# A change to a kernel

A Trainium2 kernel in Tile. Each change is traced through the code before it is run; then its result is given, and at the end why.

## The inputs

From the reference program:

~~~python
D_MODEL = 1024
BATCH = 1
SEQ = 512
DEPTH = 2
GRID_W = 64
CTX_LEN = 256
HEAD_DIM = 64
ROPE_BASE = 10000.0
EPS = 1e-6
NEG_INF = -1e30
Q_BLOCK = 128
NA_HEADS = 8
NA_WIN_R = 8
NA_WIN_C = 16
NA_QCB = 16
NA_KCB = 32
NA_WIDTH = NA_HEADS * HEAD_DIM
NA_SCALE = HEAD_DIM ** -0.5
MLA_HEADS = 8
MLA_Q_LORA = 384
MLA_KV_LORA = 256
MLA_NOPE = 64
MLA_ROPE = 32
MLA_V = 64
MLA_QK = MLA_NOPE + MLA_ROPE
MLA_WIDTH = MLA_HEADS * MLA_V
MLA_SCALE = MLA_QK ** -0.5
DIFF_HEADS = 4
DIFF_D = 64
DIFF_V = 2 * DIFF_D
DIFF_QK_WIDTH = DIFF_HEADS * 2 * DIFF_D
DIFF_WIDTH = DIFF_HEADS * DIFF_V
DIFF_SCALE = DIFF_D ** -0.5
N_BRANCH = 3
BRANCH_WIDTH = 512
IN_SPLITS = (NA_WIDTH, NA_WIDTH, NA_WIDTH,
             MLA_Q_LORA, MLA_KV_LORA, MLA_ROPE,
             DIFF_QK_WIDTH, DIFF_QK_WIDTH, DIFF_WIDTH,
             N_BRANCH * BRANCH_WIDTH, N_BRANCH * D_MODEL)
D_IN = sum(IN_SPLITS)
kernel_name = "hybrid_natten_mla_diffattn_prefix_dit"
~~~

The reference program's inputs, by name, type and shape:

~~~text
x: float32 [1, 512, 1024]
c: float32 [1, 1024]
ctx: float32 [1, 256, 1024]
c_ctx: float32 [1024]
norm_g: float32 [2, 1024]
w_ada: float32 [2, 1024, 3072]
b_ada: float32 [2, 3072]
w_in: float32 [2, 1024, 8352]
na_rpb: float32 [2, 8, 15, 31]
na_q_g: float32 [2, 64]
na_k_g: float32 [2, 64]
mla_cq_g: float32 [2, 384]
mla_ckv_g: float32 [2, 256]
w_uq: float32 [2, 384, 768]
w_ukv: float32 [2, 256, 1024]
mla_q_g: float32 [2, 96]
mla_k_g: float32 [2, 96]
diff_q_g: float32 [2, 64]
diff_k_g: float32 [2, 64]
diff_lq1: float32 [2, 64]
diff_lk1: float32 [2, 64]
diff_lq2: float32 [2, 64]
diff_lk2: float32 [2, 64]
diff_subln_g: float32 [2, 128]
w_br: float32 [2, 3, 512, 1024]
w_out: float32 [2, 1024, 1024]
~~~

## The kernel

This version passes the check below. Parts that the changes do not touch are left out, as marked.

~~~python
import math
from contextlib import ExitStack
import concourse.bass as bass
import concourse.tile as tile
from concourse import mybir
F32 = mybir.dt.float32
F32R = mybir.dt.float32r
AF = mybir.ActivationFunctionType
ALU = mybir.AluOpType
AX = mybir.AxisListType
P = 128
D = 1024
KT = 8
SEQ = 512
CTX = 256
NTOK = CTX + SEQ
NT = NTOK // P
DEPTH = 2
EPS = 1e-6
NA_SCALE = 64 ** -0.5
MLA_SCALE = 96 ** -0.5
DIFF_SCALE = 64 ** -0.5
# ... lines 23 to 30 stand in the diff
C_N = 258
# ... lines 32 to 38 stand in the diff
    return ap.bitcast(F32)
class Mixer:
    def __init__(self, ctx, tc, io):
        self.tc, self.nc, self.io = tc, tc.nc, io
        nc = self.nc
        self.cpool = ctx.enter_context(tc.tile_pool(name="cpool", bufs=1))
        self.lpool = ctx.enter_context(tc.tile_pool(name="lpool", bufs=2))
        self.wpool = ctx.enter_context(tc.tile_pool(name="wpool", bufs=1))
        self.ps = ctx.enter_context(tc.tile_pool(name="ps", bufs=1, space=bass.MemoryType.PSUM))
# ... lines 48 to 53 stand in the diff
        self.ident = c[:, C_ID:C_ID + P]
        self.ones = c[:, C_ONE:C_ONE + P]
        self.nhalf = self.cpool.tile([P, 16], F32, name="nhalf")
        nc.gpsimd.memset(self.nhalf, -0.5)
        self.x1 = self.dram.tile([SEQ, D], F32, name="x1")
    def n(self, s):
        self.uid += 1
        return f"{s}_{self.uid}"
    def sc(self):
# ... lines 63 to 69 stand in the diff
        return self.ps.tile([P, 512], F32, tag="pj", bufs=self.NPJ, name=self.n("pj"))
    def mm3(self, out, a, b, first, last):
        mm = self.nc.tensor.matmul
        mm(out, a[0], b[0], start=first, stop=False)
        mm(out, a[0], b[1], start=False, stop=False)
        mm(out, a[1], b[0], start=False, stop=last)
    def split(self, hi, lo, src, he="a", le=None):
        nc = self.nc
        if he == "a":
            nc.scalar.copy(hi, src)
        elif he == "v":
            nc.vector.tensor_copy(hi, src)
        else:
            nc.gpsimd.tensor_scalar(hi, src, 1.0, 0.0, ALU.mult, ALU.add)
        (nc.gpsimd if le == "g" else nc.vector).tensor_tensor(lo, src, f(hi), ALU.subtract)
    def gsplit(self, hi, lo, src, g):
        self.nc.scalar.activation(hi, src, AF.Copy, scale=g)
        self.nc.vector.scalar_tensor_tensor(lo, src, g, f(hi), ALU.mult, ALU.subtract)
    def unit(self, src, shape, gain=None, pool=None):
        nc = self.nc
        a, b = shape
        m = a * b
        st = self.wpool.tile([P, 768], F32, tag="ws", bufs=3, name=self.n("ws"))
        nc.sync.dma_start(st[:, :m], src.rearrange("p a b -> p (a b)"))
        w = self.wpool.tile([P, 2, 768], F32R, tag="w", bufs=5, name=self.n("w"))
        if gain is not None:
            for i in range(a):
                sl = slice(i * b, (i + 1) * b)
                nc.scalar.activation(w[:, 0, sl], st[:, sl], AF.Copy, scale=gain[:, i:i + 1])
# ... lines 99 to 105 stand in the diff
        out = []
        for k0 in range(0, k, kstep):
            u = self.unit(src[:, k0:k0 + kstep, :], (kstep, nn), None if gain is None else gain[:, k0:k0 + kstep])
            out += [(u[0][:, i, :], u[1][:, i, :]) for i in range(kstep)]
        return out
    def rstd(self, out, ss, inv, cols):
        nc = self.nc
        nc.vector.tensor_scalar(out, ss, inv, EPS, ALU.mult, ALU.add)
        nc.gpsimd.tensor_tensor(out, out, self.nhalf[:, :cols], ALU.pow)
    def setup(self):
        nc, io = self.nc, self.io
        cc = self.cpool.tile([P, KT, 2], F32, name="cc")
        nc.sync.dma_start(cc, io["cc"])
        th = self.cpool.tile([P, KT, 2], F32, name="cth")
        nc.scalar.activation(th, cc, AF.Tanh, scale=0.5)
# ... lines 121 to 124 left out
        self.L = [self.layer_params(l) for l in range(DEPTH)]
    def layer_params(self, l):
        nc, io = self.nc, self.io
        pp = self.cpool.tile([P, PP_N], F32, name=f"pp{l}")
        nc.sync.dma_start(pp, io["pp"][l])
        g = self.cpool.tile([P, 4], F32, name=f"gg{l}")
        nc.vector.scalar_tensor_tensor(g[:, 0:1], pp[:, PP_NAQ:PP_NAQ + 1], NA_SCALE, pp[:, PP_NAK:PP_NAK + 1], ALU.mult, ALU.mult)
        nc.vector.memset(g[:, 1:2], 1.0)
        nc.vector.scalar_tensor_tensor(g[0:64, 1:2], pp[0:64, PP_MQ:PP_MQ + 1], MLA_SCALE, pp[0:64, PP_MK:PP_MK + 1], ALU.mult, ALU.mult)
        lam_init = 0.8 - 0.6 * math.exp(-0.3 * l)
        nc.vector.tensor_scalar(g[:, 2:3], pp[:, PP_SUB:PP_SUB + 1], 1.0 - lam_init, None, ALU.mult)
        A, B = (self.cpool.tile([P, KT, 2], F32, name=f"{nm}{l}") for nm in "AB")
        return dict(pp=pp, g=g, lam_init=lam_init, A=A, B=B)
    def layer_rows(self, l, pool):
# ... lines 139 to 148 stand in the diff
        nc.vector.tensor_reduce(e, pr, AX.X, ALU.add)
        nc.scalar.activation(e, e, AF.Exp)
        nl = self.cpool.tile([P, 1], F32, name=f"nlam{l}")
        nc.vector.scalar_tensor_tensor(nl, e[:, 1:2], -Lp["lam_init"], e[:, 0:1], ALU.add, ALU.subtract)
        Lp["nlam"] = nl
        Lp["rows"] = r
    def ada_rows(self, l, ch, rows, pool, fast):
        nc, io = self.nc, self.io
        ps = self.bk() if fast else self.fl()
        w = io["w_ada"][l, ch]
        for k in range(KT):
            if fast:
                st = pool.tile([P, 512], F32, tag="fs", bufs=16, name=self.n("fs"))
            else:
                st = self.wpool.tile([P, 768], F32, tag="ws", bufs=3, name=self.n("ws"))[:, :512]
# ... lines 164 to 167 left out
    def ada_later(self, l, ch, pool):
        rows = pool.tile([P, 512], F32, tag="th", name=self.n("arow"))
        self.ada_rows(l, ch, rows, pool, False)
        if ch < 4:
            self.ada_ss(l, ch, rows, self.fl())
            return
        if l not in self.rowsd:
            self.rowsd[l] = self.dram.tile([2, 4, 2, 512], F32, name=f"rowsd{l}")
        for g in range(4):
            self.nc.sync.dma_start(self.rowsd[l][ch - 4, g], rows[32 * g:32 * g + 2, :])
    def ada_ss(self, l, ch, rows, pt):
        nc = self.nc
        Lp = self.L[l]
# ... lines 181 to 188 left out
        if part == 1:
            nc.vector.scalar_tensor_tensor(d, d, 1.0, col(PP_NG), ALU.add, ALU.mult)
    def ada_gate(self, l, pool):
        nc = self.nc
        strs = (0, 1) if l == 0 else (0,)
        gate = [pool.tile([P, D], F32, tag=f"gate{s}", bufs=1, name=f"gate{l}_{s}") for s in strs]
        selb = pool.tile([9, 2, P], F32, tag="selb", bufs=1, name=f"selb{l}")
        nc.sync.dma_start(selb, self.io["selb"])
        for hf in range(2):
            rows = pool.tile([9, 512], F32, tag="arow", bufs=2, name=self.n("arow"))
            nc.sync.dma_start(rows[0:8, :], self.rowsd[l][hf].rearrange("g s n -> (g s) n"))
            nc.sync.dma_start(rows[8:9, :], self.io["b_gate"][l:l + 1, hf * 512:(hf + 1) * 512])
            for s in strs:
                ps = self.bk()
# ... lines 203 to 226 stand in the diff
        ss = self.lpool.tile([P, 1], F32, tag="ssx", bufs=6, name=self.n("ssx"))
        nc.scalar.activation(junk, xt, AF.Square, accum_out=ss)
        self.rstd(ss, ss, 1.0 / D, 1)
        nc.vector.tensor_scalar(xt, xt, ss, None, ALU.mult)
    def hT_alloc(self, l):
        self.hctx = self.tc.tile_pool(name=f"hpool{l}", bufs=1, side="right")
        hpool = self.hctx.__enter__()
        self.h = [hpool.tile([P, KT, NTOK], F32R, tag=f"h{j}", name=f"h{l}_{j}") for j in range(2)]
    def make_h(self, l, pool, xn, s, ks=range(KT)):
        nc = self.nc
        A, B = self.L[l]["A"], self.L[l]["B"]
        ntl = len(xn)
        w = ntl * P
        c0 = CTX if s == 0 else 0
        for k in ks:
# ... lines 242 to 245 left out
            hi, lo = (self.h[j][:, k, c0:c0 + w] for j in range(2))
# ... lines 247 to 258 left out
    def zgate(self, l, zi, sub, pool):
        nc, io = self.nc, self.io
        ws = self.units(io["w_z"][l, zi], 4)
        zs = pool.tile([P, NTOK], F32, tag="zs", name=self.n("zs"))
        for c0, w in self.cols(l):
# ... lines 264 to 271 left out
    def proj_nd(self, l, kind, pr, pool, br):
        nc, io, Lp = self.nc, self.io, self.L[l]
        ws = self.units(io["w_qkv"][l, (0 if kind == "N" else 4) + pr], 2)
        qk = [pool.tile([P, 2, NTOK], F32R, tag="qk", name=self.n("qk")) for _ in range(2)]
        V = [pool.tile([P, 3, 256], F32R, tag="V", name=self.n("V")) for _ in range(2)]
        for tp in range(3):
            qks = []
            for t in (2 * tp, 2 * tp + 1):
# ... lines 280 to 284 left out
                qn = pool.tile([P, 384], F32, tag="qn", name=self.n("qn"))
                self.vwrite(kind, V[t // 3][:, t % 3, :], ps[:, 256:384])
                nc.scalar.activation(qn[:, o:256], ps[:, o:256], AF.Square)
                ss = pool.tile([P, 4], F32, tag="ss", name=self.n("ss"))
# ... lines 289 to 293 left out
                if kind == "D":
# ... lines 295 to 298 left out
                    else:
                        C, S = br["C"][:, t - 2], br["S"][:, t - 2]
                        t2 = pool.tile([P, 2, 2, 64], F32, tag="t2", name=self.n("t2"))
# ... lines 302 to 307 left out
            pt = self.pj()
# ... lines 309 to 313 left out
            if kind == "N":
                if not kv:
                    self.split(qk[0][:, 0, c], qk[1][:, 0, c], p3[:, 0])
                self.gsplit(qk[0][:, 1, c], qk[1][:, 1, c], p3[:, 1], Lp["g"][:, 0:1])
            else:
                o = 1 if kv else 0
                self.split(qk[0][:, o:, c], qk[1][:, o:, c], p3[:, o:])
        out = dict(V=V)
        out["q"] = lambda m, j, c0, w: qk[j][64 * m:64 * m + 64, 0, c0:c0 + w]
        out["k"] = lambda m, j, c0, w: qk[j][64 * m:64 * m + 64, 1, c0:c0 + w]
        if kind == "N":
            Vs = br["pool"].tile([P, 3, 256], F32R, tag="Vs", name=self.n("Vs"))
            nc.sync.dma_start(f(Vs[0:64, 0, :]), f(V[0][64:128, 2, :]))
            nc.sync.dma_start(f(Vs[0:64, 1:3, :]), f(V[1][64:128, 0:2, :]))
            nc.sync.dma_start(f(Vs[64:128, :, :]), f(V[1][0:64, :, :]))
# ... lines 329 to 339 stand in the diff
        nc = self.nc
        if kind == "D":
            hi, lo, s = vt[:, 0:128], vt[:, 128:256], src
        else:
            v = vt.rearrange("p (a b) -> p a b", b=64)
            hi, lo = v[:, ::3, :], v[:, 1:3, :]
            s = src if len(src.shape) == 3 else src.rearrange("p (a b) -> p a b", b=64)
        nc.scalar.copy(hi, s)
        nc.vector.tensor_tensor(lo, s, f(hi), ALU.subtract)
    def mla_prep(self, l, pool, base):
        nc, io, Lp = self.nc, self.io, self.L[l]
        r = Lp["rows"]
        br = dict(pool=pool)
        rt = base.tile([P, 384], F32, tag="qn", name=self.n("rt"))
# ... lines 354 to 367 left out
        br.update(cq=cq, ck=ck, kr=kr, ssr=ssr)
        ws = self.units(io["w_ckv"][l], 2)
        for t in range(NT):
            ps = self.pj()
            self.proj_tok(ps[:, 0:288], ws, t)
            junk = cn = base.tile([P, 384], F32, tag="qn", name=self.n("cn"))
            ss = pool.tile([P, 1], F32, tag="mss", name=self.n("mss"))
# ... lines 375 to 380 left out
            else:
                t2 = pool.tile([P, 32], F32, tag="krt", name=self.n("krt"))
# ... lines 383 to 390 left out
        for t in range(NT if l == 0 else 4):
# ... lines 392 to 394 left out
            junk = cn = base.tile([P, 384], F32, tag="qn", name=self.n("cn"))
            ss = pool.tile([P, 1], F32, tag="mss", name=self.n("mss"))
# ... lines 397 to 401 left out
    def ctrans(self, pool, cn, dst, nk, t):
        nc = self.nc
        pt = self.bk()
# ... lines 405 to 415 left out
    def proj_m(self, l, pr, pool, br):
        nc, io, Lp = self.nc, self.io, self.L[l]
# ... lines 418 to 420 left out
        q, k = ([pool.tile([P, 2, NTOK], F32R, tag="qk", name=self.n("qk")) for _ in range(2)] for _ in range(2))
        V = [pool.tile([P, 3, 256], F32R, tag="V", name=self.n("V")) for _ in range(2)]
        g = Lp["g"][0:96, 1:2]
        for t in range(NT):
# ... lines 425 to 435 left out
            qn = pool.tile([P, 384], F32, tag="qn", name=self.n("qn"))
# ... lines 437 to 440 left out
            ss = pool.tile([P, 4], F32, tag="ss", name=self.n("ss"))
# ... lines 442 to 453 left out
            if not kv:
# ... lines 455 to 457 left out
                    nc.gpsimd.tensor_tensor(x, x, Lp["rows"][:, R_MQ:R_MQ + 32].unsqueeze(1).to_broadcast([P, 2, 32]), ALU.mult)
                else:
                    C, S = br["Cq"][:, t - 2].unsqueeze(1), br["Sq"][:, t - 2].unsqueeze(1)
                    t2 = pool.tile([P, 2, 2, 64], F32, tag="t2", name=self.n("t2"))[:, 0]
# ... lines 462 to 465 left out
            pt = self.pj()
# ... lines 467 to 476 left out
        out["k"] = lambda m, j, c0, w: k[j][0:96, m, c0:c0 + w]
        return out
    def attn(self, l, kind, pr, a, zs, pool, ud):
        for grp in (range(3) if l == 0 else (1, 2)):
            self.attn_group(l, kind, a, zs, pool, ud, grp)
    def vtile(self, a, tt, m):
        v = a["V"][tt // 3][:, tt % 3, :]
        return v[:, m * P:(m + 1) * P]
    def attn_group(self, l, kind, a, zs, pool, ud, grp):
        nc, Lp = self.nc, self.L[l]
        isctx = grp == 0
        nkt = 2 if isctx else (4 if kind == "N" else 6)
        nk = nkt * P
        blk = 2
# ... lines 491 to 508 stand in the diff
                self.mm3(s[:, d0:d0 + w], qs, [a["k"](m, i, k0, w) for i in range(2)], True, True)
        def expo(src, st, m):
# ... lines 511 to 545 stand in the diff
                for m in range(2):
                    pts = newpt()
                    for j in range(2):
                        s = self.sc()
                        scores(m, s, (2 * grp + j) * P, full)
                        st = newst()
                        nc.vector.tensor_reduce(st[:, m:m + 1], s[:, 0:nk], AX.X, ALU.max, negate=True)
                        trans(normed(s[:, 0:nk], st, m), pts, j)
                    self.av2(kind, a, pts, pool, u, grp, m, nkt)
            nc.gpsimd.tensor_tensor(u, u, zs[:, c0:c0 + 256], ALU.mult)
# ... lines 556 to 584 stand in the diff
            u = pool.tile([P, 256], F32, tag="ut", name=self.n("u"))
            sq = pool.tile([P, 256], F32, tag="ut", name=self.n("dsq"))
            nc.scalar.activation(sq, o[:, 0:256], AF.Square)
            nc.vector.scalar_tensor_tensor(u, o[:, 0:256], Lp["g"][:, 2:3], zs[:, c0:c0 + 256], ALU.mult, ALU.mult)
            pn = self.bk()
            for j in range(2):
                mm(pn[:, j:j + 1], sq[:, j * P:(j + 1) * P], self.ones[:, 0:1], start=True, stop=True)
            st = newst()
            nc.vector.tensor_tensor(st[:, 0:2], r0, r0, ALU.mult)
            nc.vector.tensor_tensor(st[:, 0:2], st[:, 0:2], pn[:, 0:2], ALU.mult)
            nc.vector.tensor_scalar(st[:, 0:2], st[:, 0:2], 1.0 / P, EPS, ALU.mult, ALU.add)
            nc.gpsimd.tensor_tensor(st[:, 2:4], st[:, 0:2], self.nhalf[:, 0:2], ALU.pow)
            nc.vector.tensor_tensor(st[:, 2:4], st[:, 2:4], r0, ALU.mult)
            dg = pool.tile([P, 256], F32, tag="ut", name=self.n("dg"))
            for j in range(2):
                nc.vector.tensor_scalar(dg[:, j * P:(j + 1) * P], self.ident, st[:, 2 + j:3 + j], None, ALU.mult)
            pb = self.bk()
# ... lines 602 to 616 stand in the diff
            else:
                for j in range(2):
                    b, i = 2 * (grp - 1) + j, kt - 2
                    if b in (0, 3):
                        v = self.vtile(a, (2 if b == 0 else 4) + i, m)
                    else:
                        v = a["Vs"][:, i + b - 1, m * P:(m + 1) * P]
                    ops += [(j * P, P, v, x[:, j * P:(j + 1) * P]) for x in ph]
        for i, (d0, w, x, y) in enumerate(ops):
            nc.tensor.matmul(o[:, d0:d0 + w], x, y, start=i == 0, stop=i == len(ops) - 1)
        tmp = pool.tile([P, 256], F32, tag="ut", name=self.n("ot"))
        mine, other = slice(64 * m, 64 * m + 64), slice(64 - 64 * m, 128 - 64 * m)
        nc.scalar.copy(tmp[mine, :], o[other, 0:256])
# ... lines 630 to 640 stand in the diff
            pool = _Pool(base, bufs)
            gms = list(range(24))
            if l == 0:
                ada = [(0, 4), (0, 5), (1, 2), (1, 0), (1, 3), (1, 1)]
# ... lines 645 to 653 stand in the diff
                    kind, pr, a, zs = prev
# ... lines 655 to 672 stand in the diff
    def gm(self, l, i, pool):
        nc = self.nc
        ws = self.units(self.io["w_gm"][l, i], 4)
        for c0, w in self.cols(l):
            c = slice(c0, c0 + w)
            ps = self.fl()
            for k in range(KT):
                self.mm3(ps[:, :w], ws[k], [self.h[j][:, k, c] for j in range(2)], k == 0, k == KT - 1)
            th = pool.tile([P, 512], F32, tag="th", name=self.n("th"))[:, :w]
            nc.scalar.activation(th, ps[:, :w], AF.Tanh, scale=0.5)
            nc.sync.dma_start(self.th[i][:, c], th)
    def diff_tables(self, l, pool):
        nc = self.nc
        r = self.L[l]["rows"]
        G = r[:, R_DQ:R_DQ + 128].rearrange("p (a b) -> p a b", a=2)
        C = pool.tile([P, 4, 2, 64], F32, tag="dC", name=f"dC{l}")
        S = pool.tile([P, 4, 2, 64], F32, tag="dS", name=f"dS{l}")
        cs = []
        for o in (S_COSD, S_SIND):
            rt = pool.tile([P, 384], F32, tag="qn", name=self.n("rt"))
            nc.sync.dma_start(rt[:, 0:256], self.io["rope"][:, o:o + 256])
            cs.append(rt[:, 0:256].rearrange("p (t a) -> p t a", t=4))
        cos, sin = cs
        for t in range(4):
            nc.gpsimd.tensor_tensor(C[:, t], G, cos[:, t].unsqueeze(1).to_broadcast([P, 2, 64]), ALU.mult)
            for a, b in ((0, 32), (32, 0)):
                nc.gpsimd.tensor_tensor(S[:, t, :, a:a + 32], G[:, :, b:b + 32], sin[:, t, a:a + 32].unsqueeze(1).to_broadcast([P, 2, 32]), ALU.mult)
        return dict(G=G, C=C, S=S)
    def phase2(self, l, ud):
        nc, tc, io = self.nc, self.tc, self.io
        t0 = 0 if l == 0 else 2
        with ExitStack() as es:
            pool = es.enter_context(tc.tile_pool(name=f"p2_{l}", bufs=1))
            y = [pool.tile([P, KT, NTOK], F32R, name=f"y{l}_{j}") for j in range(2)]
            with tc.tile_pool(name=f"p2u_{l}", bufs=1, side="right") as pu, tc.tile_pool(name=f"p2a_{l}", bufs=1) as pa:
                us = []
# ... lines 709 to 716 stand in the diff
                    wbs = []
                    for b in range(3):
                        th = pa.tile([P, NTOK], F32, tag="tht", bufs=3, name=self.n("tht"))
                        nc.sync.dma_start(th[:, t0 * P:], self.th[b * KT + n][:, t0 * P:])
                        ths.append(th)
                        wbs.append(self.units(io["w_br"][l, b, n], 4))
                    for c0, w in self.cols(l):
                        c = slice(c0, c0 + w)
                        yf = pa.tile([P, 512], F32, tag="yf", bufs=2, name=self.n("yf"))[:, :w]
                        for b in range(3):
                            pb = (self.bk, self.pj, self.fl)[b]()
                            for k in range(4):
                                self.mm3(pb[:, :w], wbs[b][k], [us[4 * b + k][j][:, c] for j in range(2)], k == 0, k == 3)
                            th = ths[b][:, c]
# ... lines 731 to 739 left out
            with tc.tile_pool(name=f"p2b_{l}", bufs=1) as pb_:
                order = (0, 1, 2, 3, 4, 5)[t0:]
# ... lines 742 to 768 left out
    def run(self):
        nc, tc, io = self.nc, self.tc, self.io
        with tc.tile_pool(name="start", bufs=1) as sp:
# ... lines 772 to 789 left out
        for l in range(DEPTH):
            ud = self.phase1(l)
# ... lines 792 to 795 left out
        self.pool, self.bufs = pool, bufs
    def tile(self, shape, dt, tag, name, bufs=None):
        return self.pool.tile(shape, dt, tag=tag, name=name, bufs=self.bufs[tag] if bufs is None else bufs)
def _consts(np):
    c = np.zeros((P, C_N), np.float32)
    c[:, C_ID:C_ID + P] = np.eye(P)
    c[:, C_ONE:C_ONE + P] = 1.0
    selb = np.zeros((9, 2, P), np.float32)
    selb[8] = 1.0
    for s in range(2):
        c[s::32, C_SEL + s] = 1.0
        selb[s:8:2, s] = 1.0
    rope = np.zeros((P, S_N), np.float32)
    t = np.arange(SEQ)
    row, col = (t % 8).astype(np.float32), (t // 8).astype(np.float32)
    for co, so, dim in ((S_COSD, S_SIND, 64), (S_COSM, S_SINM, 32)):
        nf = dim // 4
        inv = np.float32(10000.0) ** (-np.arange(nf, dtype=np.float32) / np.float32(nf))
        ang = np.concatenate([row[:, None] * inv, col[:, None] * inv], -1).astype(np.float32)
        co_, si_ = np.cos(ang), np.sin(ang)
# ... lines 816 to 833 stand in the diff
    o["b_gate"] = a["b_ada"][:, 2 * D:]
    kp = lambda w: w.reshape(DEPTH, -1, P, w.shape[-1]).transpose(0, 2, 1, 3)
    o["w_ada"] = kp(a["w_ada"]).reshape(DEPTH, P, KT, 6, 512).transpose(0, 3, 1, 2, 4)
    w = kp(a["w_in"])
    na = w[..., 0:1536].reshape(DEPTH, P, KT, 3, 4, P)
    df = w[..., 2208:3744].reshape(DEPTH, P, KT, 3, 4, P)
    o["w_qkv"] = np.concatenate([z.transpose(0, 4, 1, 2, 3, 5).reshape(DEPTH, 4, P, KT, 384) for z in (na, df)], 1)
    o["w_cq"] = w[..., 1536:1920]
    o["w_ckv"] = w[..., 1920:2208]
    o["w_z"] = w[..., 3744:5280].reshape(DEPTH, P, KT, 12, P).transpose(0, 3, 1, 2, 4)
    o["w_gm"] = w[..., 5280:8352].reshape(DEPTH, P, KT, 24, P).transpose(0, 3, 1, 2, 4)
    o["w_br"] = a["w_br"].reshape(DEPTH, 3, 4, P, KT, P).transpose(0, 1, 4, 3, 2, 5)
    o["w_out"] = kp(a["w_out"]).reshape(DEPTH, P, KT, 4, 256).transpose(0, 3, 1, 2, 4)
    o["w_uq"] = kp(a["w_uq"]).reshape(DEPTH, P, 3, 4, 192).transpose(0, 3, 1, 2, 4)
    o["w_ukv"] = kp(a["w_ukv"]).reshape(DEPTH, P, 2, 4, 256).transpose(0, 3, 1, 2, 4)
    o["rpb"] = a["na_rpb"].reshape(DEPTH * 8, 15, 31).transpose(0, 2, 1)
    pad = lambda g: np.concatenate([g, np.zeros((DEPTH, P - g.shape[-1]), np.float32)], -1)[..., None]
    two = lambda g: np.concatenate([g, g], -1)[..., None]
    col = lambda g: g.reshape(DEPTH, -1, P).transpose(0, 2, 1)
    o["pp"] = np.concatenate([col(a["norm_g"]), two(a["na_q_g"]), two(a["na_k_g"]), col(a["mla_ckv_g"]), col(a["mla_cq_g"]),
# ... lines 854 to 860 stand in the diff
    import concourse.bacc as _bacc
    from concourse.bass_utils import run_bass_kernel_spmd as _run
    nc = _bacc.Bacc("TRN2", target_bir_lowering=False, num_devices=1)
    lay = _layout(_np, inputs)
    arrays, io = {}, {}
    for name, a in lay.items():
        arrays[f"in_{name}"] = a
        io[name] = nc.dram_tensor(f"in_{name}", a.shape, mybir.dt.from_np(a.dtype), kind="ExternalInput").ap()
    io["out"] = nc.dram_tensor("out_0", (SEQ, D), F32, kind="ExternalOutput").ap()
    with tile.TileContext(nc, schedule_with_timeline_sim=True) as tc:
        with ExitStack() as ctx:
            Mixer(ctx, tc, io).run()
# ... lines 873 to 875 left out
~~~

## The check

Each version is built for the chip and then run in the instruction-level simulator with its race detector on. The run must end, and the outputs must be finite and agree with the reference within bounds. A version can fail by a data race, a semaphore race, a deadlock, NaN or inf, wrong values, a read of memory that it has not written, or a refusal by the build. The simulator fills memory that was never written with NaN and refuses most reads of bytes that still belong to an earlier tile. Tile gives a tile its slot at its first write; tiles of one tag take their slots in the order in which the code first writes them, while other ready work may be reordered; a deadlock over slots is found when the kernel is built.

## Change 1, to the kernel above

~~~diff
--- before.py
+++ after.py
@@ -23,8 +23,7 @@
 NEG = -1e30
 BAND = (0, 64, 192, 256)
 QTYPE = (0, 1, 1, 2)
-OFFS = (0, -8, -16)
-NGM = (0, 1, 5) * 4
+NGM = ((0,) + (4, 0, 1) * 3 + (4, 0, 5), (0,) + (4, 0, 1) * 3 + (4, 0, 5))
 C_ID = 0
 C_ONE = 128
 C_SEL = 256
@@ -32,7 +31,8 @@
 S_COSD, S_SIND, S_COSM, S_SINM = 0, 256, 512, 640
 S_N = 768
 R_MQ, R_MK, R_DQ, R_DK, R_L = 0, 32, 64, 128, 192
-R_N = 448
+R_N = 192
+R_ALL = 448
 PP_NG, PP_NAQ, PP_NAK, PP_CKV, PP_CQ, PP_MQ, PP_MK, PP_SUB, PP_BA = 0, 8, 9, 10, 12, 15, 16, 17, 18
 PP_N = 34
 def f(ap):
@@ -48,6 +48,7 @@
         self.dram = ctx.enter_context(tc.tile_pool(name="dram", bufs=1, space=bass.MemoryType.DRAM))
         self.nsplit = 0
         self.rowsd = {}
+        self.biasd = {}
         self.uid = 0
         c = self.cst = self.cpool.tile([P, C_N], F32, name="cst")
         nc.sync.dma_start(c, io["cst"])
@@ -63,7 +64,9 @@
         return self.ps.tile([P, 1024], F32, tag="sc", bufs=self.NSC, name=self.n("sc"))
     def bk(self):
         return self.ps.tile([P, 512], F32, tag="bk", bufs=self.NBK, name=self.n("bk"))
-    NSC, NBK, NPJ, NFL = 1, 2, 2, 2
+    NS = 3
+    ORDER = "DMN"
+    NSC, NBK, NPJ, NFL = 1, 2, 3, 1
     def fl(self):
         return self.ps.tile([P, 512], F32, tag="fl", bufs=self.NFL, name=self.n("fl"))
     def pj(self):
@@ -99,7 +102,7 @@
                 nc.vector.scalar_tensor_tensor(w[:, 1, sl], st[:, sl], gain[:, i:i + 1], f(w[:, 0, sl]), ALU.mult, ALU.subtract)
         else:
             self.nsplit += 1
-            self.split(w[:, 0, :m], w[:, 1, :m], st[:, :m], "a", "g" if self.nsplit % 3 == 0 else "v")
+            self.split(w[:, 0, :m], w[:, 1, :m], st[:, :m], "a", "g" if self.nsplit % self.NS == 0 else "v")
         return [w[:, j, :m].rearrange("p (a b) -> p a b", a=a) for j in range(2)]
     def units(self, src, kstep, gain=None):
         _, k, nn = src.shape
@@ -139,10 +142,12 @@
         nc, io = self.nc, self.io
         Lp = self.L[l]
         r = self.lpool.tile([P, R_N], F32, tag="rows", bufs=1, name=f"rows{l}")
-        nc.sync.dma_start(r, io["rp"][l])
+        nc.sync.dma_start(r, io["rp"][l][:, 0:R_N])
+        lr = pool.tile([P, 256], F32, tag="lamr", bufs=1, name=f"lamr{l}")
+        nc.sync.dma_start(lr, io["rp"][l][:, R_L:R_L + 256])
         nc.vector.tensor_scalar(r[:, R_MK:R_MK + 32], r[:, R_MK:R_MK + 32], MLA_SCALE, None, ALU.mult)
         nc.vector.tensor_scalar(r[:, R_DK:R_DK + 64], r[:, R_DK:R_DK + 64], DIFF_SCALE, None, ALU.mult)
-        lv = r[:, R_L:R_L + 256].rearrange("p (a b c) -> p a b c", a=2, b=2)
+        lv = lr.rearrange("p (a b c) -> p a b c", a=2, b=2)
         pr = pool.tile([P, 2, 64], F32, tag="lamp", bufs=1, name=f"lamp{l}")
         nc.vector.tensor_tensor(pr, lv[:, :, 0, :], lv[:, :, 1, :], ALU.mult)
         e = self.lpool.tile([P, 2], F32, tag="lame", bufs=1, name=f"lame{l}")
@@ -203,24 +208,25 @@
                 nc.tensor.matmul(ps, selb[:, s, :], rows[0:9, :], start=True, stop=True)
                 nc.scalar.mul(gate[s][:, hf * 512:(hf + 1) * 512], ps, 0.25)
         return gate
-    def bias_gather(self, z):
+    def bias_gather(self, l, z):
         nc, io = self.nc, self.io
-        HL = DEPTH * 8
-        E = self.dram.tile([HL, 8, 63, 8], F32, name="rpbE")
-        self.biasd = self.dram.tile([HL, 3, P, 256], F32, name="rpbB")
-        nc.gpsimd.memset(z, 0.0)
-        for j0 in (0, 47):
-            nc.sync.dma_start(E[:, :, j0:j0 + 16, :].rearrange("h r j k -> (h r) (j k)"), z)
+        HL = 8
+        E = self.dram.tile([HL, 8, 31, 8], F32, name=f"rpbE{l}")
         for r in range(8):
-            nc.sync.dma_start(E[:, r, 16:47, :], io["rpb"][:, :, 7 - r:15 - r])
+            nc.sync.dma_start(E[:, r], io["rpb"][l * 8:(l + 1) * 8, :, 7 - r:15 - r])
         Ef = E.rearrange("h r j k -> h r (j k)")
-        for t, off in enumerate(OFFS):
-            for qc in range(16):
-                j = off + 31 - qc
-                nc.sync.dma_start(
-                    self.biasd[:, t, qc * 8:(qc + 1) * 8, :],
-                    Ef[:, :, j * 8:j * 8 + 256],
-                )
+        nc.gpsimd.memset(z, NEG)
+        self.biasd[l] = []
+        for t, b in enumerate((0, 1, 3)):
+            B = self.dram.tile([HL, P, 256], F32, name=f"rpbB{l}_{t}")
+            nc.sync.dma_start(B.rearrange("h p k -> p h k"), z.unsqueeze(1).to_broadcast([P, HL, 256]))
+            for i in range(16):
+                qc = 16 * b + i
+                cs = min(max(qc - 8, 0), 48)
+                j = cs - qc + 15
+                k0 = cs - BAND[b] // 8
+                nc.sync.dma_start(B[:, i * 8:(i + 1) * 8, k0 * 8:k0 * 8 + 128], Ef[:, :, j * 8:j * 8 + 128])
+            self.biasd[l].append(B)
     def norm_tile(self, pool, xt):
         nc = self.nc
         junk = pool.tile([P, D], F32, tag="junk", bufs=1, name=self.n("junk"))
@@ -329,11 +335,8 @@
             out["Vs"] = Vs
             out["bias"] = []
             for ty in range(3):
-                bt = br["pool"].tile([P, 3, 256], F32, tag="bias", name=self.n("bias"))
-                h0 = l * 8 + 2 * pr
-                nc.sync.dma_start(bt[:, 0:2], self.biasd[h0:h0 + 2, ty].rearrange("h p k -> p h k"))
-                nc.sync.dma_start(bt[:, 2], io["mask"][:, ty])
-                nc.gpsimd.tensor_tensor(bt[:, 0:2], bt[:, 0:2], bt[:, 2:3].to_broadcast([P, 2, 256]), ALU.add)
+                bt = br["pool"].tile([P, 2, 256], F32, tag="bias", name=self.n("bias"))
+                nc.sync.dma_start(bt, self.biasd[l][ty][2 * pr:2 * pr + 2].rearrange("h p k -> p h k"))
                 out["bias"].append(bt)
         return out
     def vwrite(self, kind, vt, src):
@@ -491,18 +494,17 @@
         c0 = grp * 256
         mm = nc.tensor.matmul
         def newpt():
-            return [[pool.tile([P, 2, 256], F32R, tag="pt", name=self.n("pt")) for _ in range(2)] for _ in range(nkt // 2)]
+            return [[pool.tile([P, n, 256], F32R, tag=f"pt{n}", name=self.n("pt")) for _ in range(2)] for n in {2: (2,), 4: (4,), 6: (4, 2)}[nkt]]
         def trans(src, pts, j):
             for b0 in range(0, nkt, 4):
                 n = min(4, nkt - b0)
                 pt = self.bk()
                 for i in range(n):
                     nc.tensor.transpose(pt[:, i * P:(i + 1) * P], src[:, (b0 + i) * P:(b0 + i + 1) * P], self.ident)
-                for i in range(0, n, 2):
-                    v = pt[:, i * P:(i + 2) * P].rearrange("p (k t) -> p k t", k=2)
-                    h, lo = (pts[(b0 + i) // 2][x][:, :, j * P:(j + 1) * P] for x in range(2))
-                    nc.scalar.copy(h, v)
-                    nc.vector.tensor_tensor(lo, v, f(h), ALU.subtract)
+                v = pt[:, :n * P].rearrange("p (k t) -> p k t", k=n)
+                h, lo = (pts[b0 // 4][x][:, :, j * P:(j + 1) * P] for x in range(2))
+                nc.scalar.copy(h, v)
+                nc.vector.tensor_tensor(lo, v, f(h), ALU.subtract)
         def scores(m, s, q0, segs):
             qs = [a["q"](m, i, q0, P) for i in range(2)]
             for d0, k0, w in segs:
@@ -511,35 +513,66 @@
             p = pool.tile([P, 768], F32, tag="P", name=self.n("P"))[:, :nk]
             nc.scalar.activation(p, src, AF.Exp, bias=st[:, m:m + 1], accum_out=st[:, 2 + m:3 + m])
             return p
+        def newst():
+            return pool.tile([P, 12], F32, tag="st", name=self.n("st"))
+        def ctx_probs():
+            s = self.sc().rearrange("p (m j k) -> p m j k", m=2, j=2)
+            for j in range(2):
+                for m in range(2):
+                    scores(m, s[:, m, j], j * P, [(0, 0, 256)])
+            st = newst()
+            nc.vector.tensor_reduce(st[:, 0:4], s.rearrange("p m j k -> p (m j) k"), AX.X, ALU.max, negate=True)
+            ps = []
+            for m in range(2):
+                p = pool.tile([P, 768], F32, tag="P", name=self.n("P"))[:, :512].rearrange("p (j k) -> p j k", j=2)
+                for j in range(2):
+                    i = 2 * m + j
+                    nc.scalar.activation(p[:, j], s[:, m, j], AF.Exp, bias=st[:, i:i + 1], accum_out=st[:, 4 + i:5 + i])
+                ps.append(p)
+            nc.vector.reciprocal(st[:, 8:12], st[:, 4:8])
+            return ps, st
+        def ctx_trans(p, pts):
+            pt = self.bk()
+            for i in range(4):
+                nc.tensor.transpose(pt[:, i * P:(i + 1) * P], p[:, i % 2, (i // 2) * P:(i // 2 + 1) * P], self.ident)
+            v = pt.rearrange("p (k t) -> p k t", k=2)
+            nc.scalar.copy(pts[0][0], v)
+            nc.vector.tensor_tensor(pts[0][1], v, f(pts[0][0]), ALU.subtract)
         def pair_scores(j):
             qt = 2 * grp + j
             s = self.sc().rearrange("p (m k) -> p m k", m=2)
-            segs = [(0, 0, 256)]
-            if not isctx:
-                segs.append((256, CTX + BAND[qt - 2], 256))
-            for m in range(2):
-                scores(m, s[:, m], qt * P, segs)
-            if not isctx:
-                nc.vector.tensor_tensor(s[:, :, 256:512], s[:, :, 256:512], a["bias"][QTYPE[qt - 2]][:, 0:2], ALU.add)
+            q, k = ([[a[x](m, i, c, w) for i in range(2)] for m in range(2)] for x, c, w in (("q", qt * P, P), ("k", 0, NTOK)))
+            for d0, k0 in ((0, 0), (256, CTX + BAND[qt - 2])):
+                for i, (x, y) in enumerate(((0, 0), (0, 1), (1, 0))):
+                    for m in range(2):
+                        mm(s[:, m, d0:d0 + 256], q[m][x], k[m][y][:, k0:k0 + 256], start=i == 0, stop=i == 2)
+            nc.vector.tensor_tensor(s[:, :, 256:512], s[:, :, 256:512], a["bias"][QTYPE[qt - 2]], ALU.add)
             return s
         def normed(src, st, m):
             p = expo(src, st, m)
             nc.vector.reciprocal(st[:, 4 + m:5 + m], st[:, 2 + m:3 + m])
             nc.vector.tensor_scalar(p, p, st[:, 4 + m:5 + m], None, ALU.mult)
             return p
-        def newst():
-            return pool.tile([P, 8], F32, tag="st", name=self.n("st"))
-        full = [(0, 0, 256)] if isctx else [(0, 0, 512), (512, 512, 256)]
+        full = [(0, 0, 512), (512, 512, 256)]
         if kind != "D":
             u = pool.tile([P, 256], F32, tag="ut", name=self.n("u"))
-            if kind == "N" or isctx:
+            if isctx:
+                ps, st = ctx_probs()
+                for m in range(2):
+                    for j in range(2):
+                        i = 8 + 2 * m + j
+                        nc.vector.tensor_scalar(ps[m][:, j], ps[m][:, j], st[:, i:i + 1], None, ALU.mult)
+                    pts = newpt()
+                    ctx_trans(ps[m], pts)
+                    self.av2(kind, a, pts, pool, u, grp, m, nkt)
+            elif kind == "N":
                 pts = [newpt() for _ in range(2)]
                 for j in range(2):
                     s = pair_scores(j)
                     st = newst()
-                    nc.vector.tensor_reduce(st[:, 0:2], s[:, :, 0:nk], AX.X, ALU.max, negate=True)
+                    nc.vector.tensor_reduce(st[:, 0:2], s, AX.X, ALU.max, negate=True)
                     for m in range(2):
-                        trans(normed(s[:, m, 0:nk], st, m), pts[m], j)
+                        trans(normed(s[:, m], st, m), pts[m], j)
                 for m in range(2):
                     self.av2(kind, a, pts[m], pool, u, grp, m, nkt)
             else:
@@ -556,29 +589,32 @@
         else:
             pts = newpt()
             r0 = pool.tile([P, 2], F32, tag="r0", name=self.n("r0"))
-            for j in range(2):
-                st = newst()
-                pm = []
-                if isctx:
-                    s = pair_scores(j)
-                    nc.vector.tensor_reduce(st[:, 0:2], s[:, :, 0:nk], AX.X, ALU.max, negate=True)
-                    pm = [expo(s[:, m, 0:nk], st, m) for m in range(2)]
-                else:
+            if isctx:
+                ps, st = ctx_probs()
+                nc.vector.tensor_copy(r0, st[:, 8:10])
+                nc.vector.scalar_tensor_tensor(st[:, 0:2], st[:, 4:6], Lp["nlam"], st[:, 10:12], ALU.mult, ALU.mult)
+                for j in range(2):
+                    nc.vector.scalar_tensor_tensor(ps[1][:, j], ps[1][:, j], st[:, j:j + 1], ps[0][:, j], ALU.mult, ALU.add)
+                ctx_trans(ps[1], pts)
+            else:
+                for j in range(2):
+                    st = newst()
+                    pm = []
                     for m in range(2):
                         s = self.sc()
                         scores(m, s, (2 * grp + j) * P, full)
                         nc.vector.tensor_reduce(st[:, m:m + 1], s[:, 0:nk], AX.X, ALU.max, negate=True)
                         pm.append(expo(s[:, 0:nk], st, m))
-                nc.vector.reciprocal(st[:, 4:6], st[:, 2:4])
-                nc.vector.tensor_copy(r0[:, j:j + 1], st[:, 4:5])
-                nc.vector.scalar_tensor_tensor(st[:, 6:7], st[:, 2:3], st[:, 5:6], Lp["nlam"], ALU.mult, ALU.mult)
-                nc.vector.scalar_tensor_tensor(pm[1], pm[1], st[:, 6:7], pm[0], ALU.mult, ALU.add)
-                trans(pm[1], pts, j)
+                    nc.vector.reciprocal(st[:, 4:6], st[:, 2:4])
+                    nc.vector.tensor_copy(r0[:, j:j + 1], st[:, 4:5])
+                    nc.vector.scalar_tensor_tensor(st[:, 6:7], st[:, 2:3], st[:, 5:6], Lp["nlam"], ALU.mult, ALU.mult)
+                    nc.vector.scalar_tensor_tensor(pm[1], pm[1], st[:, 6:7], pm[0], ALU.mult, ALU.add)
+                    trans(pm[1], pts, j)
             o = self.bk()
             ops = []
             for kt in range(nkt):
                 vh, vl = self.vtile(a, kt, 0), self.vtile(a, kt, 1)
-                ph, pl = (pts[kt // 2][i][:, kt % 2, :] for i in range(2))
+                ph, pl = (pts[kt // 4][i][:, kt % 4, :] for i in range(2))
                 ops += [(vh, ph), (vh, pl), (vl, ph)]
             for i, (x, y) in enumerate(ops):
                 mm(o[:, 0:256], x, y, start=i == 0, stop=i == len(ops) - 1)
@@ -602,15 +638,13 @@
             for j in range(2):
                 mm(pb[:, j * P:(j + 1) * P], self.ones, dg[:, j * P:(j + 1) * P], start=True, stop=True)
             nc.vector.tensor_tensor(u, u, pb[:, 0:256], ALU.mult)
-        uh = pool.tile([P, 2, 256], F32R, tag="u", name=self.n("uh"))
-        self.split(uh[:, 0, :], uh[:, 1, :], u, "g", "v")
-        nc.sync.dma_start(ud[:, :, c0:c0 + 256], f(uh))
+        nc.sync.dma_start(ud[:, c0:c0 + 256], u)
     def av2(self, kind, a, pts, pool, u, grp, m, nkt):
         nc = self.nc
         o = self.bk()
         ops = []
         for kt in range(nkt):
-            ph = [pts[kt // 2][i][:, kt % 2, :] for i in range(2)]
+            ph = [pts[kt // 4][i][:, kt % 4, :] for i in range(2)]
             if kt < 2 or kind == "M":
                 v = self.vtile(a, kt, m)
                 ops += [(0, 256, v, ph[0]), (0, 256, v, ph[1])]
@@ -630,11 +664,11 @@
         nc.vector.tensor_tensor(u[mine, :], o[mine, 0:256], tmp[mine, :], ALU.add)
     def phase1(self, l):
         nc, tc, Lp = self.nc, self.tc, self.L[l]
-        ud = self.dram.tile([3, 4, P, 2, NTOK], F32, name=f"ud{l}")
+        ud = self.dram.tile([3, 4, P, NTOK], F32, name=f"ud{l}")
         BI = {"N": 0, "M": 1, "D": 2}
         self.th = self.dram.tile([24, P, NTOK], F32, name=f"thd{l}")
         self.th = self.dram.tile([24, P, NTOK], F32, name=f"thd{l}")
-        bufs = dict(qk=6, V=4, P=3, pt=8, zs=2, u=1, ut=4, ss=4, qn=4, st=4, t2=1, r0=2, th=1,
+        bufs = dict(qk=6, V=4, P=3, pt4=4, pt2=2, zs=2, ut=5, ss=4, qn=4, st=4, t2=1, r0=2, th=1,
                     dC=1, dS=1, c2=1, c3=1, mss=4, krt=2, Vs=1, bias=2,
                     mCq=1, mSq=1, mCk=1, mSk=1, kr=1, ssr=1)
         with tc.tile_pool(name=f"p1_{l}", bufs=1) as base:
@@ -645,9 +679,9 @@
             else:
                 ada = [(1, 4), (1, 5)]
             step = 0
-            br = {"D": self.diff_tables(l, pool), "N": dict(pool=pool), "M": self.mla_prep(l, pool, pool)}
+            br = {"D": self.diff_tables(l, pool), "N": dict(pool=pool), "M": None}
             prev = None
-            order = ["M0", "N0", "D0", "M1", "N1", "D1", "M2", "N2", "D2", "M3", "N3", "D3"]
+            order = [f"{k}{i}" for i in range(4) for k in self.ORDER]
             for it in order + [None]:
                 cur = None
                 if prev:
@@ -655,18 +689,19 @@
                     self.attn(l, kind, pr, a, zs, pool, ud[BI[kind], pr])
                 if it:
                     kind, pr = it[0], int(it[1])
+                    if kind == "M" and pr == 0:
+                        br["M"] = self.mla_prep(l, pool, pool)
                     if kind == "M":
                         a = self.proj_m(l, pr, pool, br[kind])
                     else:
                         a = self.proj_nd(l, kind, pr, pool, br[kind])
                     cur = (kind, pr, a, self.zgate(l, 4 * BI[kind] + pr, None, pool))
-                if l == 0 and step == 0:
-                    self.bias_gather(pool.tile([P, 512], F32, tag="th", name="zero")[:, 0:P])
-                if prev:
-                    for g in range(NGM[step - 1]):
-                        self.gm(l, gms.pop(0), pool)
-                    if step > 4 and ada:
-                        self.ada_later(*ada.pop(0), pool)
+                if l == 0 and step in (0, 6):
+                    self.bias_gather(step // 6, pool.tile([P, 512], F32, tag="th", name="neg")[:, 0:256])
+                for g in range(NGM[l][step]):
+                    self.gm(l, gms.pop(0), pool)
+                if step > 4 and ada:
+                    self.ada_later(*ada.pop(0), pool)
                 step += 1
                 prev = cur
         return ud
@@ -709,8 +744,9 @@
                 for b in range(3):
                     for pr in range(4):
                         u = [(pu if b < 2 else pa).tile([P, NTOK], F32R, tag=f"uT{b}_{pr}_{j}", bufs=1, name=self.n("uT")) for j in range(2)]
-                        for j in range(2):
-                            nc.sync.dma_start(f(u[j][:, t0 * P:]), ud[b, pr][:, j, t0 * P:])
+                        raw = pa.tile([P, NTOK], F32, tag="uraw", bufs=3, name=self.n("uraw"))
+                        nc.sync.dma_start(raw[:, t0 * P:], ud[b, pr][:, t0 * P:])
+                        self.split(u[0][:, t0 * P:], u[1][:, t0 * P:], raw[:, t0 * P:])
                         us.append(u)
                 for n in range(KT):
                     ths = []
@@ -816,18 +852,11 @@
         for off, a, b in ((co, co_, co_), (so, -si_, si_)):
             full = np.concatenate([a, b], -1).reshape(4, P, dim).transpose(1, 0, 2)
             rope[:, off:off + 4 * dim] = full.reshape(P, 4 * dim)
-    mask = np.zeros((P, 3, 256), np.float32)
-    for ty, b in enumerate((0, 1, 3)):
-        qc = b * 16 + np.arange(P) // 8
-        kc = BAND[b] // 8 + np.arange(256) // 8
-        cs = np.clip(qc - 8, 0, 48)
-        inside = (kc[None] >= cs[:, None]) & (kc[None] < cs[:, None] + 16)
-        mask[:, ty] = np.where(inside, 0.0, NEG)
-    return c, selb, rope, mask
+    return c, selb, rope
 def _layout(np, i):
     a = {k: np.asarray(v) for k, v in i.items()}
     o = {}
-    o["cst"], o["selb"], o["rope"], o["mask"] = _consts(np)
+    o["cst"], o["selb"], o["rope"] = _consts(np)
     o["x"] = a["x"][0].reshape(8, 64, D).transpose(1, 0, 2).reshape(SEQ, D)
     o["ctx"] = a["ctx"][0]
     o["cc"] = np.stack([a["c"][0], a["c_ctx"]], -1).reshape(KT, P, 2).transpose(1, 0, 2)
@@ -854,7 +883,7 @@
                               pad(a["mla_q_g"]), pad(a["mla_k_g"]), col(a["diff_subln_g"]), col(a["b_ada"][:, :2 * D])], -1)
     rp = np.concatenate([a["mla_q_g"][:, 64:], a["mla_k_g"][:, 64:], a["diff_q_g"], a["diff_k_g"],
                          a["diff_lq1"], a["diff_lk1"], a["diff_lq2"], a["diff_lk2"]], -1)
-    o["rp"] = np.broadcast_to(rp[:, None, :], (DEPTH, P, R_N))
+    o["rp"] = np.broadcast_to(rp[:, None, :], (DEPTH, P, R_ALL))
     return {k: np.ascontiguousarray(v) for k, v in o.items()}
 def kernel(**inputs):
     import numpy as _np
~~~

### Trace

1. Hunks, in order.
- Constants: `OFFS` goes, `NGM` becomes two tuples indexed by layer and step, `R_N` is 192, `R_ALL` is 448.
- `__init__`: `self.biasd` becomes a dict.
- PSUM counts: `NSC, NBK, NPJ, NFL = 1, 2, 3, 1`. New names `NS` and `ORDER`.
- `layer_rows`: `rows` shrinks to 192 columns, new tile `lamr` [P, 256].
- `bias_gather`: per layer, E [8, 8, 31, 8] and three B tiles [8, P, 256], filled with NEG and then overwritten in windows.
- `proj_nd`: `bt` is [P, 2, 256], one DMA, no mask add.
- `attn_group`: tags `pt4` and `pt2`, new `ctx_probs` and `ctx_trans`, interleaved `pair_scores`, `st` 12 wide, `u` sent raw to `ud`.
- `phase1`: `ud` loses its hi/lo axis, bufs change, order is DMN, `mla_prep` moves to M0.
- `phase2`: `uraw` and a split there.
- Host layout: no mask, `rp` uses `R_ALL`.

2. `NGM`: the length is 1 + 9 + 3 = 13, and the loop has 12 items plus `None`, so steps 0 to 12. The sum is 0 + 15 + 9 = 24 = `list(range(24))`. No index or `pop` runs past the end. Ada: steps 5 to 12 offer 8 chances for 6 items (2 in layer 1).

3. PSUM: `sc` takes 4 KiB, two banks; 2 + 2 + 3 + 1 = 8 banks, all of them. Does one `fl` slot hang `ada_later`? `ada_rows` fills `rows` from its `fl`; `ada_ss` gets `self.fl()` as an argument, but a slot is given at first write, which follows `rows`. `gm` holds one at a time, and phase 2 takes one per `(self.bk, self.pj, self.fl)[b]()`. The body of `zgate` and the start code are left out, so their `fl` use is not judged.

4. `layer_rows`: `lr` reads columns 192:448 of `rp`, whose width is 32+32+64+64+256 = 448. `lv = lr.rearrange` reads bytes that the new DMA wrote. The other row names (`R_MQ` to `R_DK`, ending at 192) fit 192 columns.

5. `bias_gather` ranges. `E[:, r]` is [8, 31, 8]; the source `7 - r:15 - r` has 8 of 15 columns, so all of E is written.
- b=0, qc=0: cs=0, j=15, and `j * 8 + 128` = 248, exactly the row of 31×8; k0=0. qc=15: cs=7, j=7, k0=7.
- b=1, qc=16: cs=8, j=7, k0=0; qc=31: cs=23, k0=15, ending at 248.
- b=3, qc=48: cs=40, j=7, `BAND[3] // 8` = 32, k0=8; qc=63: cs=48, j=0, k0=16, ending at 256.

Nothing leaves its row. Band 2 uses type 1: qc=32 gives cs=24, k0=0, the same as b=1.

6. Is the value right? Element kc of the window reads rpb column j + kc − cs = kc − qc + 15. The old code read `off + 31 - qc` in a table padded by 16, the same centre. Outside the window the old sum was bias − 1e30; now it is −1e30, and either gives exp 0.

7. Ordering: z is set by `memset(z, NEG)`, the fill DMA reads it, and window DMAs overwrite parts of B. These are write-after-write on a tracked DRAM tile, so Tile puts waits between them. The Trainium skill says two DMAs are ordered only by a semaphore, and that a DMA source may repeat; here only the source broadcasts. Each B has a unique name, one per layer and type.

8. Is `biasd[l]` filled before it is read? Layer 0 at step 0; N0 is step 2. Layer 1 is filled at layer 0's step 6. `pr` 0 to 3 takes heads 0 to 7 of `self.biasd[l][ty][2 * pr:2 * pr + 2]`. The third `bt` of two slots waits for type 0's last reader, at group 1, j=0. That reader needs q, k, a score tile in `sc` and the already loaded first tile, none of which waits for types 1 and 2; those are read later, so no cycle forms there.

9. `newpt`: N makes two sets of [P, 4, 256], which is 4 `pt4` slots of 4. M and D use 2 `pt4` + 2 `pt2`; M's second m needs `pt2` again, freed by m=0's `av2`. Could the `bk` held by `trans` starve that `av2`? `o` for m=0 is first written earlier than the transposes for m=1, so it gets its slot first. The context path writes `pt2`, runs `av2`, then repeats. Reads `pts[kt // 4][i][:, kt % 4, :]` with kt=5 give tile 1, row 1 of 2.

10. `ctx_probs`: `s[:, m, j]` is 256 columns, m choosing the bank. Order (j0,m0), (j0,m1), (j1,m0), (j1,m1). The group at j1 starts in a bank whose j0 group has stopped; the Trainium skill's PSUM page says `first_mm` clears bits, not data, so the finished sums stay. For N and D, m is also the row half, so a bank sees one row tile only.

11. New `pair_scores` keeps two groups open, m=0 and m=1, in different banks. The second segment at 256 begins only after `stop=i == 2` of the first. Products are hi·hi, hi·lo, lo·hi, as in `mm3`. The bias add has one PSUM input.

12. Context softmax: sums in `st[:, 4:8]`, reciprocals in 8:12, i=2m+j. Scaling uses `8 + 2 * m + j`. For D, `st[:, 4:6]` × nlam × `st[:, 10:12]` is nlam·sum0/sum1, matching the old formula; `r0` copies 1/sum0 from 8:10. `st[:, 0:2]` is overwritten after the exps read it; that hazard is tracked.

13. `ctx_trans`: block i holds query tile i%2 and key tile i//2, so `(k t)` with k=2 is key tile, then 256 queries. This matches [P, 2, 256]. P has 3 slots and two are live.

14. `ud`: written `ud[:, c0:c0 + 256]` for groups 0–2 in layer 0, 1–2 in layer 1. Phase 2 reads from `t0 * P` = 256 in layer 1, so no unwritten column. `self.split` makes hi by ScalarE and lo by VectorE, all SBUF and legal.

15. `mla_prep` now comes at step 1, before `proj_m` takes `br[kind]`. Tags `u` and `pt` have no printed user left.

16. Space, phase 1: pt +4096, `u` −2048, `ut` +1024, bias −2048, `st` at most +128, rows −1024: about +128 bytes. The total cannot be formed because the `c2`/`c3` shapes are left out. Phase 2 adds 3×3072 = 9216 for `uraw`: y 49152, `pu` 49152, `uT2` 24576, `tht` 9216, `yf` 4096, `uraw` 9216, `wpool` 39936 make 185344, against about 212992; the constants and the tiles of `ada_gate` and `layer_rows` come on top and are not counted.

17. Weighing: no fault found. The riskiest new access is the windowed B write, closed by `k0 = cs - BAND[b] // 8` staying within 0 to 16. Residual risk is the unprinted use of the single `fl` slot and the phase 1 space. The forecast is a pass.

Verdict before the run: it passes the check (chance of passing: 83 in 100).

### Result

The version passed the check.

## Why change 1 passed

A near version deadlocked:

~~~text
DeadlockException: Deadlock detected!
Tile rows1_11941 (needed by I-11942, InstDMACopy from kernel.py::143) is waiting for a slot of tag 'rows' of pool 'lpool' (bufs=1); all of that tag's slots are held by rows0_156.
Tile bias_358_2060 (needed by I-2061, InstDMACopy from kernel.py::338) is waiting for a slot of tag 'bias' of pool 'p1_0' (bufs=2); all of that tag's slots are held by bias_356_2056, bias_357_2058.
Tile pt_238_1437 (needed by I-1464, InstTensorCopy from kernel.py::505) is waiting for a slot of tag 'pt2' of pool 'p1_0' (bufs=2); all of that tag's slots are held by pt_236_1435, pt_237_1436.
[cut]
~~~

From that version to this one (the hunks that bear on the fault; 11 others are left out):

~~~diff
--- before.py
+++ after.py
@@ -513,17 +514,38 @@
             nc.scalar.activation(p, src, AF.Exp, bias=st[:, m:m + 1], accum_out=st[:, 2 + m:3 + m])
             return p
+        def newst():
+            return pool.tile([P, 12], F32, tag="st", name=self.n("st"))
+        def ctx_probs():
+            s = self.sc().rearrange("p (m j k) -> p m j k", m=2, j=2)
+            for j in range(2):
+                for m in range(2):
+                    scores(m, s[:, m, j], j * P, [(0, 0, 256)])
+            st = newst()
+            nc.vector.tensor_reduce(st[:, 0:4], s.rearrange("p m j k -> p (m j) k"), AX.X, ALU.max, negate=True)
+            ps = []
+            for m in range(2):
+                p = pool.tile([P, 768], F32, tag="P", name=self.n("P"))[:, :512].rearrange("p (j k) -> p j k", j=2)
+                for j in range(2):
+                    i = 2 * m + j
+                    nc.scalar.activation(p[:, j], s[:, m, j], AF.Exp, bias=st[:, i:i + 1], accum_out=st[:, 4 + i:5 + i])
+                ps.append(p)
+            nc.vector.reciprocal(st[:, 8:12], st[:, 4:8])
+            return ps, st
+        def ctx_trans(p, pts):
+            pt = self.bk()
+            for i in range(4):
+                nc.tensor.transpose(pt[:, i * P:(i + 1) * P], p[:, i % 2, (i // 2) * P:(i // 2 + 1) * P], self.ident)
+            v = pt.rearrange("p (k t) -> p k t", k=2)
+            nc.scalar.copy(pts[0][0], v)
+            nc.vector.tensor_tensor(pts[0][1], v, f(pts[0][0]), ALU.subtract)
         def pair_scores(j):
             qt = 2 * grp + j
             s = self.sc().rearrange("p (m k) -> p m k", m=2)
-            segs = [(0, 0, 256)]
-            if not isctx:
-                segs.append((256, CTX + BAND[qt - 2], 256))
             q, k = ([[a[x](m, i, c, w) for i in range(2)] for m in range(2)] for x, c, w in (("q", qt * P, P), ("k", 0, NTOK)))
-            for d0, k0, w in segs:
+            for d0, k0 in ((0, 0), (256, CTX + BAND[qt - 2])):
                 for i, (x, y) in enumerate(((0, 0), (0, 1), (1, 0))):
                     for m in range(2):
-                        mm(s[:, m, d0:d0 + w], q[m][x], k[m][y][:, k0:k0 + w], start=i == 0, stop=i == 2)
-            if not isctx:
-                nc.vector.tensor_tensor(s[:, :, 256:512], s[:, :, 256:512], a["bias"][QTYPE[qt - 2]], ALU.add)
+                        mm(s[:, m, d0:d0 + 256], q[m][x], k[m][y][:, k0:k0 + 256], start=i == 0, stop=i == 2)
+            nc.vector.tensor_tensor(s[:, :, 256:512], s[:, :, 256:512], a["bias"][QTYPE[qt - 2]], ALU.add)
             return s
         def normed(src, st, m):
@@ -532,17 +554,24 @@
             nc.vector.tensor_scalar(p, p, st[:, 4 + m:5 + m], None, ALU.mult)
             return p
-        def newst():
-            return pool.tile([P, 8], F32, tag="st", name=self.n("st"))
-        full = [(0, 0, 256)] if isctx else [(0, 0, 512), (512, 512, 256)]
+        full = [(0, 0, 512), (512, 512, 256)]
         if kind != "D":
             u = pool.tile([P, 256], F32, tag="ut", name=self.n("u"))
-            if kind == "N" or isctx:
+            if isctx:
+                ps, st = ctx_probs()
+                for m in range(2):
+                    for j in range(2):
+                        i = 8 + 2 * m + j
+                        nc.vector.tensor_scalar(ps[m][:, j], ps[m][:, j], st[:, i:i + 1], None, ALU.mult)
+                    pts = newpt()
+                    ctx_trans(ps[m], pts)
+                    self.av2(kind, a, pts, pool, u, grp, m, nkt)
+            elif kind == "N":
                 pts = [newpt() for _ in range(2)]
                 for j in range(2):
                     s = pair_scores(j)
                     st = newst()
-                    nc.vector.tensor_reduce(st[:, 0:2], s[:, :, 0:nk], AX.X, ALU.max, negate=True)
+                    nc.vector.tensor_reduce(st[:, 0:2], s, AX.X, ALU.max, negate=True)
                     for m in range(2):
-                        trans(normed(s[:, m, 0:nk], st, m), pts[m], j)
+                        trans(normed(s[:, m], st, m), pts[m], j)
                 for m in range(2):
                     self.av2(kind, a, pts[m], pool, u, grp, m, nkt)
~~~

The easiest place to break is the split of the old `pt` tag. Context groups have `nkt` 2, so each `newpt()` makes two `pt2` tiles, and `bufs` gives `pt2=2`. The near version sent context groups of kinds N and M through `if kind == "N" or isctx:`, where `pts = [newpt() for _ in range(2)]` wants four. Both sets stay live, since `av2` runs only after both trips of `j`.

The message shows this: `pt_238`, the first tile of the second set, waits while `pt_236` and `pt_237` hold both slots. Their reader `av2` for m=0 comes behind all four `trans` calls in the code. The m=1 transposes cannot be evacuated without `pt_238` and `pt_239`, and likely hold both `bk` slots that `av2` needs. The `bias_358` and `rows1` waits are likely downstream.

Here the `if isctx:` branch calls `newpt()`, `ctx_trans(ps[m], pts)` and `self.av2(...)` inside the loop over m. Only two `pt2` tiles are live, and `o` for m=0 takes its `bk` slot before the m=1 transposes. The deciding rule is from the code and message: live tiles of a tag must fit its `bufs`. The starting kernel had the same `pts` line, protected by one `pt` tag with 8 buffers, of which context used four.

On a chip. No chip run of this version is shown, and a pass in the simulator leaves that open.

The trace in hindsight. The forecast was right. Step 9 decided it: "The context path writes `pt2`, runs `av2`, then repeats", with the `bk` order that lets `av2` run. Step 3 rested partly on left-out lines: the end of `ada_rows`, the body of `ada_ss`, the `zgate` body and the start code. Step 16 could not form the phase 1 total and left `lamr` out of it; its pool is chosen in left-out lines. The build and run settle both doubts, the single `fl` slot and the space, for the simulator.

To carry over. When one pool tag is split into several by shape, recount for each branch how many tiles of each new tag are live at once, each from its first write until its last reader has run, the small-shape branch (here context) included.
